# Two-layer decoder: S5 state-space GLU, gated FFNs, three-group masked attention

A Trainium2 kernel in Tile, and a series of changes to it. Each change is traced through the code, then its result is given.

`s5_glu` builds powers of the state matrix, forms local products for 64 chunks of four rows, and runs a chunk recurrence over two halves `sts[0]` and `sts[1]` with `scan`; `y_state` then turns states into outputs. Dense layers stream weights through `feed`, which splits each weight tile into a high and a low part and accumulates three matmuls per pair and row half in PSUM. `ffn` and `attention` reuse these blocks, with norms applied as late per-row scales and the residual kept in `self.x`. Tiles come from pools whose slots are shared by tag, and the framework derives the semaphore waits from the reads and writes of each tile. Instructions passed to `pin` also keep the order in which the code issues them.

## The inputs

The reference program's inputs, by name, type and shape:

~~~text
x: float32 [1, 256, 2048]
mix_norm: float32 [2, 2048]
ffn_norm: float32 [2, 2048]
ssm_a_re: float32 [1, 128, 64]
ssm_a_im: float32 [1, 128, 64]
ssm_log_dt: float32 [1, 128]
ssm_b_re: float32 [1, 128, 64, 16]
ssm_b_im: float32 [1, 128, 64, 16]
ssm_c_re: float32 [1, 128, 16, 64]
ssm_c_im: float32 [1, 128, 16, 64]
ssm_d: float32 [1, 2048]
w_glu: float32 [1, 2048, 4096]
kv_norm: float32 [2048]
w_kv: float32 [2048, 4096]
k_norm: float32 [128]
w_q: float32 [1, 2048, 6144]
q_norm: float32 [1, 3, 128]
w_o: float32 [1, 2048, 2048]
w_gate_up: float32 [2, 2048, 11264]
w_down: float32 [2, 5632, 2048]
~~~

## The kernel

This version passes the check below.

~~~python
import math
from contextlib import ExitStack
import numpy as np
import concourse.bacc as bacc
import concourse.bass as bass
import concourse.tile as tile
from concourse import bass_utils, mybir
from concourse._compat import with_exitstack
FP32 = mybir.dt.float32
F32R = mybir.dt.float32r
I32 = mybir.dt.int32
AF = mybir.ActivationFunctionType
ALU = mybir.AluOpType
AX = mybir.AxisListType
PSUM = bass.MemoryType.PSUM
P = 128
D = 2048
SEQ = 256
KT = 16
DFF = 5632
NF = DFF // 512
NH = 16
HD = 128
NG = 3
GI = 16
NS = 64
EPS = 1e-6
SM_SCALE = float(HD) ** -0.5
BIG = 1e30
MAGIC = 12582912.0
LOG2E = 1.4426950408889634
LN2_HI = 0.693359375
LN2_LO = -2.12194440e-4
TWO_PI_1 = 6.28125
TWO_PI_2 = 0.0019350051879882812
TWO_PI_3 = 2.0 * math.pi - TWO_PI_1 - TWO_PI_2
SIN_C = [-1.66666666e-01, 8.33333133e-03, -1.98408945e-04, 2.75266386e-06, -2.39095852e-08]
COS_C = [-4.99999995e-01, 4.16666407e-02, -1.38884035e-03, 2.47618853e-05, -2.60770891e-07]
EXP_C = [1.0 / math.factorial(k) for k in range(8)]
class Net:
    def __init__(self, ctx, tc, io):
        self.ctx, self.tc, self.nc, self.io = ctx, tc, tc.nc, io
        nc = self.nc
        self.const = ctx.enter_context(tc.tile_pool(name="const", bufs=1))
        self.xres = ctx.enter_context(tc.tile_pool(name="xres", bufs=2))
        self.act = ctx.enter_context(tc.tile_pool(name="act", bufs=6))
        self.ps_mm = ctx.enter_context(tc.tile_pool(name="ps_mm", bufs=4, space=PSUM))
        self.ps_tr = ctx.enter_context(tc.tile_pool(name="ps_tr", bufs=2, space=PSUM))
        self.ps_ms = ctx.enter_context(tc.tile_pool(name="ps_ms", bufs=2, space=PSUM))
        self.ident = self.const.tile([P, P], FP32, name="ident")
        self.mhalf = self.const.tile([P, 8], FP32, name="mhalf")
        nc.gpsimd.memset(self.mhalf, -0.5)
    def alloc_x(self):
        t = [self.xres.tile([P, 4, 512], FP32, name="xr", tag="xr") for _ in range(2)]
        self.x = [[t[th][:, nb] for nb in range(4)] for th in range(2)]
    def act_tile(self):
        return self.act.tile([P, 8, 2, SEQ], F32R, name="actt", tag="actt")
    def act_raw(self, shape):
        return self.act.tile(shape, FP32, name="actr", tag="actt")
    def open_weights(self):
        tc = self.tc
        self.wraw = self.ctx.enter_context(tc.tile_pool(name="wraw", bufs=3, side="right", reuse_waits="tile"))
        self.wsp = self.ctx.enter_context(tc.tile_pool(name="wsp", bufs=3, side="right", reuse_waits="tile"))
    def weights(self, src):
        nc = self.nc
        raw = self.wraw.tile([P, 4, 512], FP32, name="raw")
        nc.sync.dma_start(out=raw, in_=src)
        out = []
        for half in range(2):
            r = raw[:, 2 * half:2 * half + 2]
            hi = self.wsp.tile([P, 2, 512], F32R, name="whi")
            lo = self.wsp.tile([P, 2, 512], F32R, name="wlo")
            nc.scalar.copy(out=hi, in_=r)
            nc.vector.tensor_tensor(out=lo, in0=r, in1=hi.bitcast(FP32), op=ALU.subtract)
            for k in range(2):
                out.append((hi[:, k], lo[:, k]))
        return out
    def open_block(self, n):
        return [[self.ps_mm.tile([P, 512], FP32, name="mm") for _ in range(2)], 0, n]
    def feed(self, blk, src, lhs):
        nc = self.nc
        ps, k, n = blk
        for hi, lo in self.weights(src):
            a = lhs[k]
            for th in range(2):
                ts = slice(th * P, (th + 1) * P)
                nc.tensor.matmul(ps[th], lhsT=a[:, 0, ts], rhs=hi, start=(k == 0), stop=False)
                nc.tensor.matmul(ps[th], lhsT=a[:, 0, ts], rhs=lo, start=False, stop=False)
                nc.tensor.matmul(ps[th], lhsT=a[:, 1, ts], rhs=hi, start=False, stop=(k == n - 1))
            k += 1
        blk[1] = k
    def block(self, srcs, lhs):
        blk = self.open_block(4 * len(srcs))
        for src in srcs:
            self.feed(blk, src, lhs)
        return blk[0]
    def residual(self, nb, ps, dst=None):
        nc = self.nc
        for th in range(2):
            nc.vector.tensor_tensor(out=(self.x[th][nb] if dst is None else dst[th]),
                                    in0=self.x[th][nb], in1=ps[th], op=ALU.add)
    def stats_begin(self):
        self.ss = [self.const.tile([P, 4], FP32, name=f"ss{th}", tag=f"ss{th}", bufs=2) for th in range(2)]
    def stats(self, work, nb):
        nc = self.nc
        for th in range(2):
            junk = work.tile([P, 512], FP32, name="junk")
            nc.scalar.activation(out=junk, in_=self.x[th][nb], func=AF.Square,
                                 accum_out=self.ss[th][:, nb:nb + 1])
    def stats_end(self):
        nc = self.nc
        rs = []
        for th in range(2):
            m = self.const.tile([P, 1], FP32, name=f"m{th}", tag=f"m{th}", bufs=2)
            r = self.const.tile([P, 1], FP32, name=f"r{th}", tag=f"r{th}", bufs=2)
            nc.vector.tensor_reduce(out=m, in_=self.ss[th], axis=AX.X, op=ALU.add)
            nc.vector.tensor_scalar(out=m, in0=m, scalar1=1.0 / D, scalar2=EPS, op0=ALU.mult, op1=ALU.add)
            nc.gpsimd.tensor_tensor(out=r, in0=m, in1=self.mhalf[:, 0:1], op=ALU.pow)
            rs.append(r)
        return rs
    def xT_part(self, nb, sets):
        nc = self.nc
        for kp in range(2):
            ps = self.ps_tr.tile([P, 2, SEQ], FP32, name="tr")
            for k in range(2):
                for th in range(2):
                    c = (2 * kp + k) * P
                    nc.tensor.transpose(out=ps[:, k, th * P:(th + 1) * P], in_=self.x[th][nb][:, c:c + P],
                                        identity=self.ident)
            for k in range(2):
                kt = 4 * nb + 2 * kp + k
                for gains, lhs in sets:
                    a, g = lhs[kt], gains[:, kt:kt + 1]
                    nc.scalar.activation(out=a[:, 0], in_=ps[:, k], func=AF.Copy, scale=g)
                    nc.vector.scalar_tensor_tensor(out=a[:, 1], in0=ps[:, k], scalar=g,
                                                   in1=a[:, 0].bitcast(FP32), op0=ALU.mult, op1=ALU.subtract)
    def new_lhs(self):
        t = [self.act_tile() for _ in range(2)]
        return [t[k // 8][:, k % 8] for k in range(KT)]
    def gain_tile(self, name):
        t = self.const.tile([P, KT], FP32, name=name)
        self.nc.sync.dma_start(out=t, in_=self.io[name])
        return t
    def s5_glu(self):
        tc, nc, io = self.tc, self.nc, self.io
        late = tc.alloc_tile_pool(name="s5late", bufs=1)
        early = tc.alloc_tile_pool(name="s5early", bufs=1, side="right")
        V, G, A = nc.vector, nc.gpsimd, nc.scalar
        xc = self.act_raw([P, 32, 2, 4, GI])
        spp = early.tile([P, 3, 64], FP32, name="spp")
        nc.sync.dma_start(out=spp, in_=io["sp"])
        pairs = early.tile([P, P], FP32, name="pairs")
        nc.sync.dma_start(out=pairs, in_=io["pairs"])
        for q in range(2):
            nc.sync.dma_start(out=xc[:, 16 * q:16 * q + 16], in_=io["x_c"][:, 16 * q:16 * q + 16])
        masks = late.tile([P, 2], FP32, name="masks")
        nc.sync.dma_start(out=masks, in_=io["masks"])
        nc.sync.dma_start(out=self.ident, in_=io["ident"])
        pin = tc.keep_in_program_order
        def tl(nm, n=64, dt=FP32):
            return early.tile([P, n], dt, name=nm)
        def ts(out, i, s1, s2, o0, o1=None):
            if o1 is None:
                V.tensor_scalar(out=out, in0=i, scalar1=s1, scalar2=None, op0=o0)
            else:
                V.tensor_scalar(out=out, in0=i, scalar1=s1, scalar2=s2, op0=o0, op1=o1)
        def stt(out, i, s, j, o0, o1):
            V.scalar_tensor_tensor(out=out, in0=i, scalar=s, in1=j, op0=o0, op1=o1)
        def tt(out, i, j, o, eng=None):
            ins = (eng or V).tensor_tensor(out=out, in0=i, in1=j, op=o)
            if eng is G:
                pin(ins)
        def exp(out, x, nm):
            t, n, e = tl(nm + "t"), tl(nm + "n"), tl(nm + "e", 64, I32)
            ts(x, x, -87.0, 88.0, ALU.max, ALU.min)
            ts(t, x, LOG2E, MAGIC, ALU.mult, ALU.add)
            ts(n, t, -MAGIC, None, ALU.add)
            stt(x, n, -LN2_HI, x, ALU.mult, ALU.add)
            stt(x, n, -LN2_LO, x, ALU.mult, ALU.add)
            ts(e, n, float(2 ** 23), float(127 * 2 ** 23), ALU.mult, ALU.add)
            ts(t, x, EXP_C[7], None, ALU.mult)
            for k in range(6, 0, -1):
                stt(t, t, EXP_C[k], x, ALU.add, ALU.mult)
            stt(out, t, 1.0, e.bitcast(FP32), ALU.add, ALU.mult)
        bts = {}
        def load_b(qr):
            bt = early.tile([P, 2, 16, GI], FP32, name="bt", bufs=2)
            nc.sync.dma_start(out=bt, in_=io["b"][:, :, 16 * qr:16 * qr + 16])
            gb = early.tile([P, 16, GI], FP32, name="gb", bufs=2)
            nc.sync.dma_start(out=gb, in_=io["gain_b"][:, 16 * qr:16 * qr + 16])
            bts[qr] = (bt, gb)
        gps = {}
        def gain_b(qr):
            bt, gb = bts[qr]
            if qr < 2:
                g = early.tile([P, 2, 16, 4, GI], FP32, name="gp", tag="gp", bufs=2)
            else:
                g = self.xres.tile([P, 2, 16, 4, GI], FP32, name="gp", tag="xr")
            tt(g[:, :, :, 3], bt, gb.unsqueeze(1).broadcast_to([P, 2, 16, GI]),
               ALU.mult, G)
            gps[qr] = g
        def stats():
            ssc = early.tile([P, 2, 4], FP32, name="ssc")
            for q in range(2):
                for s in range(4):
                    junk = early.tile([P, 32, GI], FP32, name="xjunk", tag="gt", bufs=4)
                    A.activation(out=junk, in_=xc[:, 16 * q:16 * q + 16, :, s].rearrange("p j x i -> p (j x) i"), func=AF.Square,
                                 accum_out=ssc[:, q, s:s + 1])
            ps = self.ps_ms.tile([P, 4], FP32, name="ms")
            for q in range(2):
                nc.tensor.matmul(ps, lhsT=pairs, rhs=ssc[:, q], start=(q == 0), stop=(q == 1))
            rc = early.tile([P, 4], FP32, name="rc")
            ts(rc, ps, 1.0 / D, EPS, ALU.mult, ALU.add)
            G.tensor_tensor(out=rc, in0=rc, in1=self.mhalf[:, 0:4], op=ALU.pow)
            for s in range(4):
                v = xc[:, :, :, s].rearrange("p j x i -> p (j x) i")
                ts(v, v, rc[:, s:s + 1], None, ALU.mult)
        stats()
        for qr in (0, 1, 3, 2):
            load_b(qr)
            gain_b(qr)
        lr, dt, mag = tl("lr"), tl("dt"), tl("mag")
        li = spp[:, 1]
        ldt = tl("ldt")
        V.tensor_copy(out=ldt, in_=spp[:, 2])
        exp(dt, ldt, "e1")
        ang, q, sn, cs = tl("ang"), tl("q"), tl("sn"), tl("cs")
        tt(ang, li, dt, ALU.mult)
        ts(q, ang, 1.0 / (2.0 * math.pi), MAGIC, ALU.mult, ALU.add)
        ts(q, q, -MAGIC, None, ALU.add)
        stt(ang, q, -TWO_PI_1, ang, ALU.mult, ALU.add)
        stt(ang, q, -TWO_PI_2, ang, ALU.mult, ALU.add)
        stt(ang, q, -TWO_PI_3, ang, ALU.mult, ALU.add)
        ts(ang, ang, 0.5, None, ALU.mult)
        tt(q, ang, ang, ALU.mult)
        for dst, cc in ((sn, SIN_C), (cs, COS_C)):
            ts(dst, q, cc[4], None, ALU.mult)
            for k in range(3, -1, -1):
                stt(dst, dst, cc[k], q, ALU.add, ALU.mult)
        stt(sn, sn, 1.0, ang, ALU.add, ALU.mult)
        ts(cs, cs, 1.0, None, ALU.add)
        xr = tl("xr")
        ts(lr, spp[:, 0], -1e-4, None, ALU.min)
        tt(xr, lr, dt, ALU.mult)
        exp(mag, xr, "e2")
        lam = early.tile([P, 2, 64], FP32, name="lam")
        t1, t2 = tl("t1"), tl("t2")
        stt(t1, sn, 2.0, cs, ALU.mult, ALU.mult)
        tt(lam[:, 1], t1, mag, ALU.mult)
        stt(t2, sn, -2.0, sn, ALU.mult, ALU.mult)
        stt(lam[:, 0], t2, 1.0, mag, ALU.add, ALU.mult)
        def form(nm, z):
            f = late.tile([P, 2, 2, 64], FP32, name=nm)
            V.tensor_copy(out=f[:, 0, 0], in_=z[:, 0])
            V.tensor_copy(out=f[:, 1, 1], in_=z[:, 0])
            V.tensor_copy(out=f[:, 1, 0], in_=z[:, 1])
            ts(f[:, 0, 1], z[:, 1], -1.0, None, ALU.mult)
            return f
        def cmul(out, f, z):
            pr = early.tile([P, 2, 2, 64], FP32, name="pr", tag="gprv", bufs=1)
            tt(pr, f, z.unsqueeze(1).broadcast_to([P, 2, 2, 64]), ALU.mult)
            tt(out, pr[:, :, 0], pr[:, :, 1], ALU.add)
        pf = [form("pf1", lam)]
        z = lam
        for k in range(2, 5):
            z2 = early.tile([P, 2, 64], FP32, name=f"pw{k}")
            cmul(z2, pf[0], z)
            pf.append(form(f"pf{k}", z2))
            z = z2
        ub = [None, None]
        def build_u(h):
            ub[h] = self.act_raw([P, 16, 2, 2, NS])
            for q4 in range(4):
                ps = self.ps_tr.tile([P, 4, 2, NS], FP32, name="tr")
                for j in range(4):
                    for y in range(2):
                        src = xc[64 * h:64 * h + 64, 2 * (4 * q4 + j) + y].rearrange("p x s i -> p (x s i)")
                        nc.tensor.transpose(out=ps[:, j, y], in_=src,
                                            identity=self.ident[64 * h:64 * h + 64, 64 * h:64 * h + 64])
                for xx in range(2):
                    A.activation(out=ub[h][:, 4 * q4:4 * q4 + 4, :, xx], in_=ps, func=AF.Copy,
                                 scale=masks[:, xx:xx + 1])
        gts = {}
        def build_g(qr, eng, nm):
            mo = 16 * qr
            g = gps[qr]
            b = g[:, :, :, 3]
            for s in range(2, -1, -1):
                f = pf[2 - s][:, :, :, mo:mo + 16]
                for k in range(2):
                    pr = early.tile([P, 2, 16, GI], FP32, name="gpr", tag="gpr" + nm, bufs=1)
                    tt(pr, f[:, k].unsqueeze(3).broadcast_to([P, 2, 16, GI]), b, ALU.mult, eng)
                    tt(g[:, k, :, s], pr[:, 0], pr[:, 1], ALU.add, eng)
            gts[qr] = []
            for j2 in range(4):
                gtt = early.tile([P, 2, 2, P], FP32, name="gt", tag="gt", bufs=4)
                gts[qr].append(gtt)
                ps = self.ps_tr.tile([P, 2, 2, P], FP32, name="tr")
                for j in range(2):
                    for ri in range(2):
                        nc.tensor.transpose(out=ps[:, j, ri],
                                            in_=g[:, ri, 4 * j2 + 2 * j:4 * j2 + 2 * j + 2].rearrange(
                                                "p x s i -> p (x s i)"),
                                            identity=self.ident)
                A.copy(out=gtt, in_=ps)
        def build_v(qr, st):
            for j2 in range(4):
                ps = self.ps_mm.tile([P, 2, 2, 2, NS], FP32, name="mm")
                for j in range(2):
                    jq = 2 * j2 + j
                    ju = (qr % 2) * 8 + jq
                    for ri in range(2):
                        for y in range(2):
                            nc.tensor.matmul(ps[64 * y:64 * y + 64, j, ri],
                                             lhsT=gts[qr][j2][:, j, ri, 64 * y:64 * y + 64],
                                             rhs=ub[qr // 2][:, ju, y].rearrange("p x c -> p (x c)"),
                                             start=True, stop=True)
                for j in range(2):
                    m0 = (qr % 2) * 16 + 4 * j2 + 2 * j
                    A.copy(out=st[:, 1:64, :, m0:m0 + 2].rearrange("p c r m -> p r m c"),
                           in_=ps[:, j, :, :, 0:63])
        cp = late.tile([P, 2, 64, GI], FP32, name="cp")
        def coefs():
            den, nr = tl("den"), tl("nr")
            tt(t1, lr, lr, ALU.mult)
            tt(t2, li, li, ALU.mult)
            tt(den, t1, t2, ALU.add)
            V.reciprocal(out=den, in_=den)
            ts(nr, lam[:, 0], -1.0, None, ALU.add)
            f = late.tile([P, 2, 2, 64], FP32, name="cform")
            ni = lam[:, 1]
            tt(t1, nr, lr, ALU.mult)
            tt(t2, ni, li, ALU.mult)
            tt(t1, t1, t2, ALU.add)
            tt(f[:, 0, 0], t1, den, ALU.mult)
            tt(t1, ni, lr, ALU.mult)
            tt(t2, nr, li, ALU.mult)
            tt(t1, t2, t1, ALU.subtract)
            tt(f[:, 0, 1], t1, den, ALU.mult)
            V.tensor_copy(out=f[:, 1, 0], in_=f[:, 0, 1])
            ts(f[:, 1, 1], f[:, 0, 0], -1.0, None, ALU.mult)
            return f
        def cmulb(out, f, k, src, nm, eng, pool):
            pr = pool.tile([P, 2, 16, GI], FP32, name="fpr", tag="fpr" + nm, bufs=1)
            tt(pr, f.unsqueeze(3).broadcast_to([P, 2, 16, GI]), src, ALU.mult, eng)
            tt(out, pr[:, 0], pr[:, 1], ALU.add, eng)
        def build_c(qr, eng, nm):
            mo = 16 * qr
            ct = early.tile([P, 2, 16, GI], FP32, name="ct", tag="ct", bufs=1)
            nc.sync.dma_start(out=ct, in_=io["c"][:, :, mo:mo + 16])
            for k in range(2):
                cmulb(cp[:, k, mo:mo + 16], cform[:, k, :, mo:mo + 16], k, ct, nm, eng, late)
        mt = self.act_raw([P, 4, 64, GI])
        G.memset(mt[:, 0:3], 0.0)
        ds = early.tile([P, 2, 64], FP32, name="ds")
        dmask = early.tile([P, GI], FP32, name="dmask")
        nc.sync.dma_start(out=ds, in_=io["dsk"])
        nc.sync.dma_start(out=dmask, in_=io["dmask"])
        tt(ds[:, 0], ds[:, 0], ds[:, 1], ALU.mult, G)
        def build_m(qr):
            mo = 16 * qr
            cbs = []
            for j4 in range(2):
                cb = early.tile([P, 2, 4, 2, 32], FP32, name="cb", tag="cb", bufs=2)
                for y in range(2):
                    pin(A.activation(out=cb[:, :, :, y],
                                     in_=cp[:, :, mo + 8 * j4:mo + 8 * j4 + 8].rearrange("p r (j x) o -> p r j (x o)", x=2),
                                     func=AF.Copy, scale=masks[:, y:y + 1]))
                cbs.append(cb)
            ps = self.ps_ms.tile([P, 16, GI], FP32, name="ms")
            for j in range(8):
                for ri in range(2):
                    for xx in range(2):
                        pin(nc.tensor.matmul(ps[64 * xx:64 * xx + 64, 2 * j:2 * j + 2],
                                             lhsT=gps[qr][:, ri, 2 * j + xx].rearrange("p s i -> p (s i)"),
                                             rhs=cbs[j // 4][:, ri, j % 4, :, 16 * xx:16 * xx + 16],
                                             start=(ri == 0), stop=(ri == 1)))
            pin(A.copy(out=mt[:, 3, mo:mo + 16], in_=ps))
        def finish_m(qr):
            mo = 16 * qr
            dst = mt[:, 3, mo:mo + 16]
            dsm = early.tile([P, 16, GI], FP32, name="dsm")
            tt(dsm, ds[:, 0, mo:mo + 16].unsqueeze(2).broadcast_to([P, 16, GI]),
               dmask.unsqueeze(1).broadcast_to([P, 16, GI]), ALU.mult, G)
            tt(dst, dst, dsm, ALU.add, G)
            for t in range(3):
                n = 16 * (t + 1)
                for xx in range(2):
                    nc.sync.dma_start(out=mt[64 * xx:64 * xx + n, t, mo:mo + 16],
                                      in_=mt[64 * xx + 64 - n:64 * xx + 64, 3, mo:mo + 16])
        def step(h, c):
            f, st = pf[3][:, :, :, 32 * h:32 * h + 32], sts[h]
            pr = late.tile([P, 2, 2, 32], FP32, name=f"spr{h}", tag=f"spr{h}", bufs=1)
            sm = late.tile([P, 2, 32], FP32, name=f"ssm{h}", tag=f"ssm{h}", bufs=1)
            yield lambda: pin(V.tensor_tensor(out=pr, in0=f, in1=st[:, c].unsqueeze(1).broadcast_to([P, 2, 2, 32]),
                                              op=ALU.mult))
            yield lambda: pin(V.tensor_tensor(out=sm, in0=pr[:, :, 0], in1=pr[:, :, 1], op=ALU.add))
            yield lambda: pin(V.tensor_tensor(out=st[:, c + 1], in0=st[:, c + 1], in1=sm, op=ALU.add))
        def scan(*runs):
            def ops(h, c0, c1):
                for c in range(c0, c1):
                    yield from step(h, c)
            its = [ops(*r) for r in runs]
            while its:
                for it in list(its):
                    op = next(it, None)
                    if op is None:
                        its.remove(it)
                    else:
                        op()
        fb = {}
        def build_f(qr, eng, nm):
            mo = 16 * qr
            bd = [late.tile([P, 2, 2, 4, 8, GI], FP32, name="fbd", tag="fbd", bufs=2) for _ in range(2)]
            fds = []
            for t in range(4):
                fd = late.tile([P, 2, 16, GI], FP32, name="fd", tag="fd", bufs=4)
                for k in range(2):
                    cmulb(fd[:, k], pf[t][:, :, k, mo:mo + 16], k, cp[:, :, mo:mo + 16], nm, eng, late)
                fds.append(fd)
            for j4 in range(2):
                for t in range(4):
                    for y in range(2):
                        pin(A.activation(out=bd[j4][:, y, :, t], in_=fds[t][:, :, 8 * j4:8 * j4 + 8], func=AF.Copy,
                                         scale=masks[:, y:y + 1]))
            fb[qr] = bd
        def y_local(qr, j4, pool):
            ps = pool.tile([P, 4, 4, 2, GI], FP32, name="mm" if pool is self.ps_mm else "ms")
            for j in range(4):
                jq = 4 * j4 + j
                for y in range(2):
                    for xx in range(2):
                        pin(nc.tensor.matmul(ps[64 * xx:64 * xx + 64, j, :, y],
                                             lhsT=ub[qr // 2][:, (qr % 2) * 8 + jq, y, xx],
                                             rhs=mt[:, :, 2 * (8 * qr + jq) + y],
                                             start=(j == 0 and y == 0), stop=False, skip_group_check=True))
            return ps
        def y_state(qr, j4, ps, st, gtile):
            for j in range(4):
                for ri in range(2):
                    for xx in range(2):
                        mq = 2 * (4 * j4 + j) + xx
                        pin(nc.tensor.matmul(ps[64 * xx:64 * xx + 64, j],
                                             lhsT=st[:, 0:64, ri, (qr % 2) * 16 + mq],
                                             rhs=fb[qr][j4][:, :, ri, :, mq - 8 * j4].rearrange("p y t o -> p t y o"),
                                             start=False, stop=(ri == 1), skip_group_check=True))
            gm = late.tile([P, 4, 4, 2, GI], FP32, name="gm", tag="gm", bufs=1)
            pin(A.activation(out=gm.rearrange("p t j y o -> p j t (y o)"),
                             in_=ps.rearrange("p j t y o -> p j t (y o)"), func=AF.Gelu_apprx_tanh))
            pt = self.ps_tr.tile([P, 4, 2, NS], FP32, name="tr")
            for t in range(4):
                pin(nc.tensor.transpose(out=pt[:, t], in_=gm[:, t].rearrange("p j y o -> p (j y o)"),
                                        identity=self.ident))
            for xx in range(2):
                kt = 2 * (2 * (qr % 2) + j4) + xx
                hi = gtile[:, kt, 0].rearrange("p (c t) -> p t c", t=4)
                lo = gtile[:, kt, 1].rearrange("p (c t) -> p t c", t=4)
                pin(A.copy(out=hi, in_=pt[:, :, xx]))
                tt(lo, pt[:, :, xx], hi.bitcast(FP32), ALU.subtract)
        sts = [self.act_raw([P, NS, 2, 32])]
        G.memset(sts[0][:, 0], 0.0)
        sts.append(self.act_raw([P, NS, 2, 32]))
        G.memset(sts[1][:, 0], 0.0)
        build_u(0)
        for qr in range(2):
            build_g(qr, V, "v")
            build_v(qr, sts[0])
        build_u(1)
        build_g(2, V, "v")
        build_v(2, sts[1])
        build_g(3, G, "g")
        build_v(3, sts[1])
        LEAD = 14
        cform = coefs()
        for qr in range(2):
            build_c(qr, V, "v")
        scan((0, 1, LEAD))
        scan((0, LEAD, 40), (1, 1, 41 - LEAD))
        for qr in range(2, 4):
            build_c(qr, G, "g")
        for qr in range(4):
            build_m(qr)
        build_f(0, G, "g")
        for qr in range(4):
            finish_m(qr)
        early.release()
        self.open_weights()
        scan((0, 40, 63), (1, 41 - LEAD, 64 - LEAD))
        yl = [y_local(qr, j4, self.ps_mm) for qr in range(2) for j4 in range(2)]
        gtile = [self.act_tile() for _ in range(2)]
        scan((1, 64 - LEAD, 63))
        for qr in range(2):
            if qr == 1:
                build_f(qr, G, "g")
            for j4 in range(2):
                y_state(qr, j4, yl[2 * qr + j4], sts[0], gtile[0])
        lhs = [gtile[k // 8][:, k % 8] for k in range(KT)]
        gb0 = self.open_block(16)
        vb0 = self.open_block(16)
        for blk, nb, c in [(gb0, 4, 0), (gb0, 4, 1), (vb0, 0, 0), (vb0, 0, 1)]:
            self.feed(blk, io["w_glu"][nb, c], lhs)
        for qr in range(2, 4):
            build_f(qr, *((G, "g") if qr == 2 else (V, "v")))
            for j4 in range(2):
                y_state(qr, j4, y_local(qr, j4, self.ps_ms), sts[1], gtile[1])
        for blk, nb in ((gb0, 4), (vb0, 0)):
            for c in range(2, 4):
                self.feed(blk, io["w_glu"][nb, c], lhs)
        late.release()
        with tc.tile_pool(name="glu", bufs=2, reuse_waits="tile") as work:
            gains = {n: self.gain_tile(n) for n in ("g_ffn0", "g_mix1", "g_kv", "g_ffn1")}
            self.alloc_x()
            for th in range(2):
                for nb in range(4):
                    nc.sync.dma_start(out=self.x[th][nb], in_=io["x_t"][th][:, nb * 512:(nb + 1) * 512])
            self.stats_begin()
            for nb in range(4):
                ps = gb0[0] if nb == 0 else self.block([io["w_glu"][4 + nb, c] for c in range(4)], lhs)
                sg = []
                for th in range(2):
                    s = work.tile([P, 512], FP32, name="sg", bufs=4)
                    nc.scalar.activation(out=s, in_=ps[th], func=AF.Sigmoid)
                    sg.append(s)
                ps = vb0[0] if nb == 0 else self.block([io["w_glu"][nb, c] for c in range(4)], lhs)
                for th in range(2):
                    nc.vector.tensor_tensor(out=sg[th], in0=ps[th], in1=sg[th], op=ALU.mult)
                    nc.vector.tensor_tensor(out=self.x[th][nb], in0=self.x[th][nb], in1=sg[th], op=ALU.add)
                self.stats(work, nb)
                if nb == 0:
                    nxt = [(gains["g_ffn0"], self.new_lhs())]
                self.xT_part(nb, nxt)
            return [l for _, l in nxt], self.stats_end(), gains
    def ffn(self, layer, lhs, rs, nxt=None, out=None):
        nc, io = self.nc, self.io
        with self.tc.tile_pool(name=f"ffn{layer}", bufs=2, reuse_waits="tile") as work:
            rr = None
            for phase, fbs in enumerate((range(0, 6), range(6, NF))):
                hts = {}
                for f in fbs:
                    sg, hh = [], []
                    ps = self.block([io["w_gu"][layer, f, c] for c in range(4)], lhs)
                    for th in range(2):
                        s = work.tile([P, 512], FP32, name="sg", bufs=4)
                        nc.scalar.activation(out=s, in_=ps[th], func=AF.Silu, scale=rs[th])
                        sg.append(s)
                    ps = self.block([io["w_gu"][layer, NF + f, c] for c in range(4)], lhs)
                    for th in range(2):
                        nc.vector.scalar_tensor_tensor(out=sg[th], in0=ps[th], scalar=rs[th], in1=sg[th],
                                                       op0=ALU.mult, op1=ALU.mult)
                    i = f - fbs[0]
                    if i % 2 == 0:
                        ht = self.act_tile()
                    for kp in range(2):
                        pt = self.ps_tr.tile([P, 2, SEQ], FP32, name="tr")
                        for k in range(2):
                            for th in range(2):
                                c = (2 * kp + k) * P
                                nc.tensor.transpose(out=pt[:, k, th * P:(th + 1) * P], in_=sg[th][:, c:c + P],
                                                    identity=self.ident)
                        k0 = 4 * (i % 2) + 2 * kp
                        nc.scalar.copy(out=ht[:, k0:k0 + 2, 0], in_=pt)
                        nc.vector.tensor_tensor(out=ht[:, k0:k0 + 2, 1], in0=pt,
                                                in1=ht[:, k0:k0 + 2, 0].bitcast(FP32), op=ALU.subtract)
                    for k in range(4):
                        hts[4 * i + k] = ht[:, 4 * (i % 2) + k]
                last = phase == 1
                if last and out is None:
                    self.stats_begin()
                    nxt = [(g, self.new_lhs()) for g in nxt]
                for nb in range(4):
                    ps = self.block([io["w_down"][layer, nb, f] for f in fbs], hts)
                    if last and out is not None:
                        for th in range(2):
                            o = work.tile([P, 512], FP32, name="o")
                            nc.vector.tensor_tensor(out=o, in0=self.x[th][nb], in1=ps[th], op=ALU.add)
                            nc.scalar.dma_start(out=out[th][:, nb * 512:(nb + 1) * 512], in_=o)
                    else:
                        self.residual(nb, ps)
                    if last and out is None:
                        self.stats(work, nb)
                        self.xT_part(nb, nxt)
            if out is None:
                return [l for _, l in nxt], self.stats_end()
    def attention(self, kvl, ql, rs, gain):
        nc, io, tc = self.nc, self.io, self.tc
        work = tc.alloc_tile_pool(name="attn", bufs=2, reuse_waits="tile")
        dm0 = work.tile([P, NG, P], FP32, name="dm0", bufs=1)
        dm1 = work.tile([P, NG, SEQ], FP32, name="dm1", bufs=1)
        hg = work.tile([P, 4], FP32, name="hg", bufs=1)
        nc.sync.dma_start(out=dm0, in_=io["dist0"])
        nc.sync.dma_start(out=dm1, in_=io["dist1"])
        nc.sync.dma_start(out=hg, in_=io["headg"])
        r2 = []
        for th in range(2):
            t = work.tile([P, 1], FP32, name=f"r2{th}", bufs=1)
            nc.vector.tensor_scalar(out=t, in0=rs[th], scalar1=rs[th], scalar2=1.0 / HD, op0=ALU.mult, op1=ALU.mult)
            r2.append(t)
        def head_norm(ps, dst, g):
            ns = []
            for th in range(2):
                sq = work.tile([P, 4, HD], FP32, name="sq", bufs=1)
                nc.scalar.activation(out=sq, in_=ps[th].rearrange("p (h e) -> p h e", h=4), func=AF.Square)
                ssq = work.tile([P, 4], FP32, name="ssq")
                nc.vector.tensor_reduce(out=ssq, in_=sq, axis=AX.X, op=ALU.add)
                nc.vector.tensor_scalar(out=ssq, in0=ssq, scalar1=r2[th], scalar2=EPS, op0=ALU.mult, op1=ALU.add)
                sc = work.tile([P, 4], FP32, name="sc")
                nc.gpsimd.tensor_tensor(out=sc, in0=ssq, in1=self.mhalf[:, 0:4], op=ALU.pow)
                nc.vector.tensor_scalar(out=sc, in0=sc, scalar1=rs[th], scalar2=None, op0=ALU.mult)
                qs = work.tile([P, 4, HD], FP32, name="qs", bufs=2)
                nc.vector.tensor_tensor(out=qs, in0=ps[th].rearrange("p (h e) -> p h e", h=4),
                                        in1=sc.unsqueeze(2).broadcast_to([P, 4, HD]), op=ALU.mult)
                ns.append(qs)
            for hp in range(2):
                pt = self.ps_tr.tile([P, 2, SEQ], FP32, name="tr")
                for hh in range(2):
                    for th in range(2):
                        nc.tensor.transpose(out=pt[:, hh, th * P:(th + 1) * P], in_=ns[th][:, 2 * hp + hh],
                                            identity=self.ident)
                nc.scalar.activation(out=dst[:, 2 * hp:2 * hp + 2], in_=pt, func=AF.Copy, scale=hg[:, g:g + 1])
        kT = self.act_raw([P, NH, SEQ])
        vv = self.act_raw([P, 2, D])
        for nb in range(4):
            ps = self.block([io["w_kv"][nb, c] for c in range(4)], kvl)
            head_norm(ps, kT[:, 4 * nb:4 * nb + 4], 3)
        for nb in range(4):
            ps = self.block([io["w_kv"][4 + nb, c] for c in range(4)], kvl)
            for th in range(2):
                nc.scalar.activation(out=vv[:, th, nb * 512:(nb + 1) * 512], in_=ps[th], func=AF.Copy,
                                     scale=rs[th])
        oT = self.new_lhs()
        for hb in range(4):
            qT = []
            for g in range(NG):
                ps = self.block([io["w_q"][g * 4 + hb, c] for c in range(4)], ql)
                t = work.tile([P, 4, SEQ], FP32, name="qT", bufs=4)
                head_norm(ps, t, g)
                qT.append(t)
            for hh in range(4):
                h = 4 * hb + hh
                cs = [-(2.0 ** (-8.0 * (h * NG + g + 1) / (NG * NH))) / SM_SCALE for g in range(NG)]
                pp = []
                for th in range(2):
                    n = P * (th + 1)
                    sc = work.tile([P, NG, n], FP32, name=f"s{th}", bufs=1)
                    dm = dm0 if th == 0 else dm1
                    if th == 0:
                        pa = self.ps_ms.tile([P, NG, P], FP32, name="ms")
                        pss = [pa[:, g] for g in range(NG)]
                    else:
                        pa = self.ps_ms.tile([P, 2, SEQ], FP32, name="ms")
                        pb = self.ps_ms.tile([P, SEQ], FP32, name="ms")
                        pss = [pa[:, 0], pa[:, 1], pb]
                    for g in range(NG):
                        nc.tensor.matmul(pss[g], lhsT=qT[g][:, hh, th * P:(th + 1) * P], rhs=kT[:, h, 0:n],
                                         start=True, stop=True)
                    for g in range(NG):
                        nc.vector.scalar_tensor_tensor(out=sc[:, g], in0=dm[:, g], scalar=cs[g], in1=pss[g],
                                                       op0=ALU.mult, op1=ALU.add)
                    mx = work.tile([P, 1], FP32, name="mx")
                    nc.vector.tensor_reduce(out=mx, in_=sc.rearrange("p g n -> p (g n)"), axis=AX.X, op=ALU.max)
                    nc.vector.tensor_scalar(out=mx, in0=mx, scalar1=-SM_SCALE, scalar2=None, op0=ALU.mult)
                    z = work.tile([P, 1], FP32, name="z")
                    nc.scalar.activation(out=sc, in_=sc, func=AF.Exp, scale=SM_SCALE, bias=mx, accum_out=z)
                    nc.vector.reciprocal(out=z, in_=z)
                    pr = work.tile([P, n], FP32, name=f"p{th}", bufs=2)
                    nc.vector.tensor_tensor(out=pr, in0=sc[:, 0], in1=sc[:, 1], op=ALU.add)
                    nc.vector.tensor_tensor(out=pr, in0=pr, in1=sc[:, 2], op=ALU.add)
                    nc.vector.tensor_scalar(out=pr, in0=pr, scalar1=z, scalar2=None, op0=ALU.mult)
                    pp.append(pr)
                pt = self.ps_tr.tile([P, 3, P], FP32, name="tr")
                nc.tensor.transpose(out=pt[:, 0], in_=pp[0], identity=self.ident)
                nc.tensor.transpose(out=pt[:, 1], in_=pp[1][:, 0:P], identity=self.ident)
                nc.tensor.transpose(out=pt[:, 2], in_=pp[1][:, P:SEQ], identity=self.ident)
                pT = work.tile([P, 3, P], FP32, name="pT", bufs=1)
                nc.scalar.copy(out=pT, in_=pt)
                po = self.ps_ms.tile([P, SEQ], FP32, name="ms")
                nc.tensor.matmul(po, lhsT=vv[:, 0, h * HD:(h + 1) * HD], rhs=pT[:, 0:2].rearrange("p a b -> p (a b)"),
                                 start=True, stop=False)
                nc.tensor.matmul(po[:, P:SEQ], lhsT=vv[:, 1, h * HD:(h + 1) * HD], rhs=pT[:, 2],
                                 start=False, stop=True)
                a = oT[h]
                nc.scalar.copy(out=a[:, 0], in_=po)
                nc.vector.tensor_tensor(out=a[:, 1], in0=po, in1=a[:, 0].bitcast(FP32), op=ALU.subtract)
        self.stats_begin()
        nxt = (gain, self.new_lhs())
        for nb in range(4):
            ps = self.block([io["w_o"][nb, c] for c in range(4)], oT)
            self.residual(nb, ps)
            for th in range(2):
                junk = work.tile([P, 512], FP32, name="sq", tag="sq", bufs=1)
                nc.scalar.activation(out=junk, in_=self.x[th][nb], func=AF.Square,
                                     accum_out=self.ss[th][:, nb:nb + 1])
            self.xT_part(nb, [nxt])
        rs = self.stats_end()
        work.release()
        return nxt[1], rs
@with_exitstack
def yoco_kernel(ctx: ExitStack, tc: tile.TileContext, io: dict):
    net = Net(ctx, tc, io)
    (l0,), rs, gains = net.s5_glu()
    (kvl, ql), rs = net.ffn(0, l0, rs, nxt=[gains["g_kv"], gains["g_mix1"]])
    l1, rs = net.attention(kvl, ql, rs, gains["g_ffn1"])
    net.ffn(1, l1, rs, out=io["out"])
def _chunks(w):
    k, n = w.shape
    return np.ascontiguousarray(w.reshape(k // 512, 4, P, n // 512, 512).transpose(3, 0, 2, 1, 4))
def _layouts(x, mix_norm, ffn_norm, ssm_a_re, ssm_a_im, ssm_log_dt, ssm_b_re, ssm_b_im, ssm_c_re, ssm_c_im,
             ssm_d, w_glu, kv_norm, w_kv, k_norm, w_q, q_norm, w_o, w_gate_up, w_down):
    f = np.float32
    ca = np.ascontiguousarray
    def gmaj(a):
        r = a.reshape((32, 2, 2) + a.shape[1:])
        return r
    def pstate(a):
        return gmaj(a).transpose(1, 3, 0, 2).reshape(P, 64)
    ldt = np.broadcast_to(ssm_log_dt[0][:, None], (128, NS))
    sp = np.stack([pstate(ssm_a_re[0]), pstate(ssm_a_im[0]), pstate(ldt)], axis=1)
    def pb(a):
        return gmaj(a).transpose(1, 3, 0, 2, 4).reshape(P, 64, GI)
    b = np.stack([pb(ssm_b_re[0]), pb(ssm_b_im[0])], axis=1)
    cT = [ssm_c_re[0].transpose(0, 2, 1), ssm_c_im[0].transpose(0, 2, 1)]
    c = np.stack([pb(t) for t in cT], axis=1)
    pairs = np.tile(np.eye(NS, dtype=f), (2, 2))
    gm = mix_norm[0].reshape(32, 2, 2, GI)
    gain_b = np.broadcast_to(gm.transpose(1, 0, 2, 3)[:, None], (2, NS, 32, 2, GI)).reshape(P, 64, GI)
    def xrow(a):
        r = a.reshape(32, 2, 2, GI).transpose(2, 3, 0, 1).reshape(2, 1, GI, 64)
        return np.broadcast_to(r, (2, 4, GI, 64)).reshape(P, 64)
    dsk = np.stack([xrow(ssm_d[0]), xrow(mix_norm[0])], axis=1)
    dmask = np.zeros((2, 4, GI, GI), f)
    dmask[:, 3] = np.eye(GI, dtype=f)
    dmask = dmask.reshape(P, GI)
    rows = np.arange(P)
    masks = np.stack([rows < 64, rows >= 64], axis=1).astype(f)
    x2 = x.reshape(SEQ, D)
    wg = w_glu[0].reshape(8, 4, 2, 2, GI, 2 * D).transpose(0, 3, 1, 2, 4, 5).reshape(D, 2 * D)
    t = np.arange(SEQ)[:, None]
    s = np.arange(SEQ)[None, :]
    dd = t - s
    oks = [(dd >= 0) & (dd <= 128), (dd >= 0) & (dd % 4 == 0), (dd >= 0) & (dd % 16 == 0)]
    dist = np.stack([np.where(o, dd, BIG) for o in oks], axis=1).astype(f)
    def gv(v):
        return ca(v.reshape(KT, P).T)
    return {
        "ident": np.eye(P, dtype=f),
        "sp": sp, "b": b, "c": c, "pairs": pairs, "gain_b": gain_b, "dsk": dsk, "dmask": dmask, "masks": masks,
        "x_c": x2.reshape(NS, 4, 2, 32, 32).reshape(NS, 4, 2, 32, 2, GI).transpose(2, 0, 3, 4, 1, 5).reshape(P, 32, 2, 4, GI), "x_t": x2.reshape(2, P, D),
        "g_ffn0": gv(ffn_norm[0]), "g_ffn1": gv(ffn_norm[1]), "g_mix1": gv(mix_norm[1]), "g_kv": gv(kv_norm),
        "headg": np.concatenate([q_norm[0], k_norm[None]], axis=0).T,
        "dist0": dist[:P, :, :P], "dist1": dist[P:],
        "w_glu": _chunks(wg), "w_kv": _chunks(w_kv), "w_q": _chunks(w_q[0]), "w_o": _chunks(w_o[0]),
        "w_gu": np.stack([_chunks(w_gate_up[i]) for i in range(2)]),
        "w_down": np.stack([_chunks(w_down[i]) for i in range(2)]),
    }
def kernel(**inputs):
    arrays = {k: np.ascontiguousarray(v) for k, v in _layouts(**{k: np.asarray(v) for k, v in inputs.items()}).items()}
    nc = bacc.Bacc("TRN2", target_bir_lowering=False, num_devices=1)
    io = {k: nc.dram_tensor(k, v.shape, FP32, kind="ExternalInput").ap() for k, v in arrays.items()}
    out = nc.dram_tensor("out", (2, P, D), FP32, kind="ExternalOutput")
    io["out"] = out.ap()
    with tile.TileContext(nc) as tc:
        yoco_kernel(tc, io)
    res = bass_utils.run_bass_kernel_spmd(nc, [arrays], core_ids=[0])
    return res.results[0]["out"].reshape(1, SEQ, D)
~~~

## The check

Each version is built for the chip and then run in the instruction-level simulator with its race detector on. The run must end, and the outputs must be finite and agree with the reference within bounds. A version can fail by a data race (a PSUM bank conflict among them), a semaphore race, a deadlock, NaN or inf, wrong values, a read of memory that it has not written, or a refusal by the build. The simulator fills memory that was never written with NaN and refuses most reads of bytes that still belong to an earlier tile. Tile gives a tile its slot at its first write; tiles of one tag take their slots in the order in which the code first writes them, while other ready work may be reordered; a deadlock over slots is found when the kernel is built.

## Change 1, to the kernel above

~~~diff
--- before.py
+++ after.py
@@ -390,17 +390,14 @@
                                       in_=mt[64 * xx + 64 - n:64 * xx + 64, 3, mo:mo + 16])
         def step(h, c):
             f, st = pf[3][:, :, :, 32 * h:32 * h + 32], sts[h]
-            pr = late.tile([P, 2, 2, 32], FP32, name=f"spr{h}", tag=f"spr{h}", bufs=1)
-            sm = late.tile([P, 2, 32], FP32, name=f"ssm{h}", tag=f"ssm{h}", bufs=1)
+            pr = late.tile([P, 2, 2, 32], FP32, name=f"spr{h}", bufs=1)
+            sm = late.tile([P, 2, 32], FP32, name=f"ssm{h}", bufs=1)
             yield lambda: pin(V.tensor_tensor(out=pr, in0=f, in1=st[:, c].unsqueeze(1).broadcast_to([P, 2, 2, 32]),
                                               op=ALU.mult))
             yield lambda: pin(V.tensor_tensor(out=sm, in0=pr[:, :, 0], in1=pr[:, :, 1], op=ALU.add))
             yield lambda: pin(V.tensor_tensor(out=st[:, c + 1], in0=st[:, c + 1], in1=sm, op=ALU.add))
         def scan(*runs):
-            def ops(h, c0, c1):
-                for c in range(c0, c1):
-                    yield from step(h, c)
-            its = [ops(*r) for r in runs]
+            its = [(op for c in range(c0, c1) for op in step(h, c)) for h, c0, c1 in runs]
             while its:
                 for it in list(its):
                     op = next(it, None)
@@ -663,8 +660,8 @@
                     nc.scalar.activation(out=sc, in_=sc, func=AF.Exp, scale=SM_SCALE, bias=mx, accum_out=z)
                     nc.vector.reciprocal(out=z, in_=z)
                     pr = work.tile([P, n], FP32, name=f"p{th}", bufs=2)
-                    nc.vector.tensor_tensor(out=pr, in0=sc[:, 0], in1=sc[:, 1], op=ALU.add)
-                    nc.vector.tensor_tensor(out=pr, in0=pr, in1=sc[:, 2], op=ALU.add)
+                    nc.gpsimd.tensor_tensor(out=pr, in0=sc[:, 0], in1=sc[:, 1], op=ALU.add)
+                    nc.gpsimd.tensor_tensor(out=pr, in0=pr, in1=sc[:, 2], op=ALU.add)
                     nc.vector.tensor_scalar(out=pr, in0=pr, scalar1=z, scalar2=None, op0=ALU.mult)
                     pp.append(pr)
                 pt = self.ps_tr.tile([P, 3, P], FP32, name="tr")
~~~

The explicit tags of `pr` and `sm` in `step` go, `scan` builds its iterators from generator expressions instead of `ops`, and attention's two adds into `pr` move to `nc.gpsimd`. Two things are to be checked: whether each iterator in `its` calls `step` with its own run's `h` and `c`, and whether the moved adds read `sc` after the `Exp` and finish before the `tensor_scalar` by `z`.

Python evaluates the first iterable of a generator expression, `range(c0, c1)`, when the generator is made, but looks up `h` only when `step(h, c)` is called. All generators of the list share the comprehension's one `h`, which holds its last value before `while its:` begins. `scan((0, 1, LEAD))` has one run and is unharmed. In `scan((0, LEAD, 40), (1, 1, 41 - LEAD))` both iterators call `step` with h = 1.

Both therefore take `pr` under the name `spr1`, one tag with `bufs=1`. Iterator 0 writes its `pr` and holds the only slot. The next pinned instruction is iterator 1's write of its own `pr`, which needs that slot. The slot is freed by iterator 0's `sm` add, which is pinned behind that write. Each waits for the other, and the build stops. Half 0 would also miss its products in slots 15 to 63, but that shows only in a run.

The moved adds touch `sc` and `pr` in `work`, depend on the `Exp`, and feed the `tensor_scalar`; that place holds.

Verdict: it deadlocks.

Result: the version deadlocked.

~~~text
DeadlockException: Deadlock detected!
Tile spr1_812 (needed by I-814, InstTensorTensor from kernel.py::395) is waiting for a slot of tag 'spr1' (without tag= or offset=, a tile's tag is its name) of pool 's5late' (bufs=1); all of that tag's slots are held by spr1_809.
Tile whi_2301 (needed by I-2303, InstTensorCopy from kernel.py::73) is waiting for a slot of tag 'whi' (without tag= or offset=, a tile's tag is its name) of pool 'wsp' (bufs=3); all of that tag's slots are held by whi_2263, whi_2267, whi_2297.
Tile raw_2455 (needed by I-2456, InstDMACopy from kernel.py::67) is waiting for a slot of tag 'raw' (without tag= or offset=, a tile's tag is its name) of pool 'wraw' (bufs=3); all of that tag's slots are held by raw_2295, raw_2329, raw_2363.
[cut]
~~~

## Change 2, to the kernel above

~~~diff
--- before.py
+++ after.py
@@ -359,21 +359,17 @@
         tt(ds[:, 0], ds[:, 0], ds[:, 1], ALU.mult, G)
         def build_m(qr):
             mo = 16 * qr
-            cbs = []
-            for j4 in range(2):
-                cb = early.tile([P, 2, 4, 2, 32], FP32, name="cb", tag="cb", bufs=2)
-                for y in range(2):
-                    pin(A.activation(out=cb[:, :, :, y],
-                                     in_=cp[:, :, mo + 8 * j4:mo + 8 * j4 + 8].rearrange("p r (j x) o -> p r j (x o)", x=2),
-                                     func=AF.Copy, scale=masks[:, y:y + 1]))
-                cbs.append(cb)
+            cb = early.tile([P, 2, 8, 2, 32], FP32, name="cb", tag="cb", bufs=1)
+            for y in range(2):
+                pin(A.activation(out=cb[:, :, :, y], in_=cp[:, :, mo:mo + 16].rearrange("p r (j x) o -> p r j (x o)", x=2),
+                                 func=AF.Copy, scale=masks[:, y:y + 1]))
             ps = self.ps_ms.tile([P, 16, GI], FP32, name="ms")
             for j in range(8):
                 for ri in range(2):
                     for xx in range(2):
                         pin(nc.tensor.matmul(ps[64 * xx:64 * xx + 64, 2 * j:2 * j + 2],
                                              lhsT=gps[qr][:, ri, 2 * j + xx].rearrange("p s i -> p (s i)"),
-                                             rhs=cbs[j // 4][:, ri, j % 4, :, 16 * xx:16 * xx + 16],
+                                             rhs=cb[:, ri, j, :, 16 * xx:16 * xx + 16],
                                              start=(ri == 0), stop=(ri == 1)))
             pin(A.copy(out=mt[:, 3, mo:mo + 16], in_=ps))
         def finish_m(qr):
@@ -488,12 +484,12 @@
         scan((0, 40, 63), (1, 41 - LEAD, 64 - LEAD))
         yl = [y_local(qr, j4, self.ps_mm) for qr in range(2) for j4 in range(2)]
         gtile = [self.act_tile() for _ in range(2)]
-        scan((1, 64 - LEAD, 63))
         for qr in range(2):
             if qr == 1:
                 build_f(qr, G, "g")
             for j4 in range(2):
                 y_state(qr, j4, yl[2 * qr + j4], sts[0], gtile[0])
+        scan((1, 64 - LEAD, 63))
         lhs = [gtile[k // 8][:, k % 8] for k in range(KT)]
         gb0 = self.open_block(16)
         vb0 = self.open_block(16)
@@ -663,8 +659,8 @@
                     nc.scalar.activation(out=sc, in_=sc, func=AF.Exp, scale=SM_SCALE, bias=mx, accum_out=z)
                     nc.vector.reciprocal(out=z, in_=z)
                     pr = work.tile([P, n], FP32, name=f"p{th}", bufs=2)
-                    nc.vector.tensor_tensor(out=pr, in0=sc[:, 0], in1=sc[:, 1], op=ALU.add)
-                    nc.vector.tensor_tensor(out=pr, in0=pr, in1=sc[:, 2], op=ALU.add)
+                    nc.gpsimd.tensor_tensor(out=pr, in0=sc[:, 0], in1=sc[:, 1], op=ALU.add)
+                    nc.gpsimd.tensor_tensor(out=pr, in0=pr, in1=sc[:, 2], op=ALU.add)
                     nc.vector.tensor_scalar(out=pr, in0=pr, scalar1=z, scalar2=None, op0=ALU.mult)
                     pp.append(pr)
                 pt = self.ps_tr.tile([P, 3, P], FP32, name="tr")
~~~

`build_m` fills one `cb` with `bufs=1` instead of two half-size tiles, `scan((1, 64 - LEAD, 63))` moves behind the first `y_state` loop, and attention's two adds into `pr` go to `nc.gpsimd`. Two things are to be checked: whether `cb` is refilled only after the previous `qr`'s matmuls have read it, and whether `sts[1]` is complete before any `y_state` reads it.

The new `cb` holds 2 * 8 * 2 * 32 fp32 values, 4 KiB per partition, as much as the two tiles it replaces. Two pinned activations fill it, and 8 * 2 * 2 = 32 pinned matmuls read it, with `j` selecting the block that `cbs[j // 4]` and `j % 4` selected. The next `qr` writes a new `cb` to the single slot only after those 32 matmuls release it. They precede that write in the pinned order and need nothing from it, so the refill is ordered and no circle forms.

Half 1 still takes c = 1 to 26, 27 to 49 and 50 to 62 once each. Of the two halves, the first `y_state` loop reads only `sts[0]`, whose last c, 62, lies in `scan((0, 40, 63), (1, 41 - LEAD, 64 - LEAD))`. The moved call precedes the loop that passes `sts[1]`, so those matmuls wait for its writes, and nothing in the first loop waits for the moved call.

The GpSimd adds use `sc` and `pr` from the SBUF pool `work`, between the `Exp` and the `tensor_scalar`.

Verdict: it passes the check.

Result: the version passed the check.

## Change 3, to the kernel above

~~~diff
--- before.py
+++ after.py
@@ -663,8 +663,8 @@
                     nc.scalar.activation(out=sc, in_=sc, func=AF.Exp, scale=SM_SCALE, bias=mx, accum_out=z)
                     nc.vector.reciprocal(out=z, in_=z)
                     pr = work.tile([P, n], FP32, name=f"p{th}", bufs=2)
-                    nc.vector.tensor_tensor(out=pr, in0=sc[:, 0], in1=sc[:, 1], op=ALU.add)
-                    nc.vector.tensor_tensor(out=pr, in0=pr, in1=sc[:, 2], op=ALU.add)
+                    nc.gpsimd.tensor_tensor(out=pr, in0=sc[:, 0], in1=sc[:, 1], op=ALU.add)
+                    nc.gpsimd.tensor_tensor(out=pr, in0=pr, in1=sc[:, 2], op=ALU.add)
                     nc.vector.tensor_scalar(out=pr, in0=pr, scalar1=z, scalar2=None, op0=ALU.mult)
                     pp.append(pr)
                 pt = self.ps_tr.tile([P, 3, P], FP32, name="tr")
~~~

The two adds that sum the three groups of `sc` into `pr` in `attention` move from `nc.vector` to `nc.gpsimd`. Two things are to be checked: whether every operand of the moved adds lies in memory that GpSimd can access, and whether the adds are ordered after the `Exp` that writes `sc` and before both the `tensor_scalar` by `z` and the next head's write of `sc`.

`sc` and `pr` are allocated from `work`, opened by `tc.alloc_tile_pool(name="attn", bufs=2, reuse_waits="tile")` with no PSUM space, so both lie in SBUF. The scores in `pss[g]` are in PSUM, which GpSimd cannot access according to the Trainium skill's page "GPSIMD Engine Reference", but they are read by `nc.vector.scalar_tensor_tensor`, which stays on Vector. The moved adds read `sc[:, 0]`, `sc[:, 1]`, `sc[:, 2]` and `pr` only, so every operand is in reach.

The `Exp` writes `sc` in place on Scalar, so both adds depend on it and wait for its completion. The second add reads and rewrites `pr`, so it depends on the first. The `tensor_scalar` reads `pr`, written by GpSimd, and waits for the second add. The next head's `sc` is a new tile under `s0` or `s1` with `bufs=1`; its first write needs the slot, which is released only after every access to the old tile, both adds included. Neither add needs anything from the next head, so no wait closes on itself.

Verdict: it passes the check.

Result: the version passed the check.
